# A change to a kernel

A Trainium2 kernel in raw Bass for eight cores. Each change is traced through the code before it is run; then its result is given, and at the end why.

## The inputs

From the reference program:

~~~python
D_MODEL = 1024
BATCH = 4
SEQ = 4096
DEPTH = 2
FOURIER_GROUPS = 4
FOURIER_GROUP_DIM = D_MODEL // 8
FOURIER_WIDTH = FOURIER_GROUPS * FOURIER_GROUP_DIM
DIFF_HEADS = 4
DIFF_QK_DIM = D_MODEL // 16
DIFF_V_DIM = 2 * DIFF_QK_DIM
DIFF_WIDTH = DIFF_HEADS * DIFF_V_DIM
DIFF_QK_WIDTH = DIFF_HEADS * 2 * DIFF_QK_DIM
EVEN_IN_WIDTH = FOURIER_WIDTH + 2 * DIFF_QK_WIDTH + DIFF_WIDTH
EVEN_MIX_WIDTH = FOURIER_WIDTH + DIFF_WIDTH
Q_BLOCK = 128
REL_BUCKETS = 32
REL_MAX_DIST = 128
SGU_CHUNK = 128
SGU_GROUPS = 8
SGU_WIDTH = D_MODEL
SGU_GROUP_DIM = SGU_WIDTH // SGU_GROUPS
D_FF = ((-(-8 * D_MODEL // 3) + 255) // 256) * 256
RMS_EPS = 1e-6
N_EVEN = (DEPTH + 1) // 2
N_ODD = DEPTH // 2
kernel_name = 'hybrid_fourier_diffattn_sgu_encoder'
def setup_inputs(seed: int = 0) -> dict:
    key = jax.random.key(seed)
    ks = jax.random.split(key, 20)
    f32 = jnp.float32
    nrm = lambda k, shape, scale: jax.random.normal(k, shape, f32) * scale
    gain = lambda k, shape: 1.0 + 0.02 * jax.random.normal(k, shape, f32)
    return {
        'x': jax.random.normal(ks[0], (BATCH, SEQ, D_MODEL), f32),
        'rel_bias_table': nrm(ks[1], (REL_BUCKETS, DIFF_HEADS), 0.5),
        'norm_mix_g': gain(ks[2], (DEPTH, D_MODEL)),
        'norm_ffn_g': gain(ks[3], (DEPTH, D_MODEL)),
        'even_w_in': nrm(ks[4], (N_EVEN, D_MODEL, EVEN_IN_WIDTH), D_MODEL ** -0.5),
        'even_w_out': nrm(ks[5], (N_EVEN, EVEN_MIX_WIDTH, D_MODEL), EVEN_MIX_WIDTH ** -0.5),
        'diff_lambda': nrm(ks[6], (N_EVEN, 4, DIFF_QK_DIM), 0.1),
        'diff_subln_g': gain(ks[7], (N_EVEN, DIFF_V_DIM)),
        'odd_w_uv': nrm(ks[8], (N_ODD, D_MODEL, 2 * SGU_WIDTH), D_MODEL ** -0.5),
        'odd_v_norm_g': gain(ks[9], (N_ODD, SGU_WIDTH)),
        'odd_w_s': nrm(ks[10], (N_ODD, SGU_GROUPS, SGU_CHUNK, SGU_CHUNK), SGU_CHUNK ** -0.5),
        'odd_b_s': gain(ks[11], (N_ODD, SGU_GROUPS, SGU_CHUNK)),
        'odd_w_out': nrm(ks[12], (N_ODD, SGU_WIDTH, D_MODEL), SGU_WIDTH ** -0.5),
        'ffn_w1': nrm(ks[13], (DEPTH, D_MODEL, D_FF), D_MODEL ** -0.5),
        'ffn_w3': nrm(ks[14], (DEPTH, D_MODEL, D_FF), D_MODEL ** -0.5),
        'ffn_w2': nrm(ks[15], (DEPTH, D_FF, D_MODEL), D_FF ** -0.5),
        'final_norm_g': gain(ks[16], (D_MODEL,)),
    }
~~~

## The kernel

This version passes the check below. Parts that the changes do not touch are left out, as marked.

~~~python
import math
import numpy as np
import ml_dtypes
from contextlib import ExitStack
import concourse.bass as bass
import concourse.mybir as mybir
from concourse.bass_utils import run_bass_kernel_spmd
F32 = mybir.dt.float32
BF16 = mybir.dt.bfloat16
I32 = mybir.dt.int32
AF = mybir.ActivationFunctionType
ALU = mybir.AluOpType
D = 1024
S = 4096
# ... lines 15 to 37 left out
class KB:
    def __init__(self, nc, es):
        self.nc = nc
        self.es = es
        self.eng = dict(pe=nc.tensor, act=nc.scalar, dve=nc.vector, pool=nc.gpsimd, sp=nc.sync)
        self.esem = {k: es.enter_context(nc.semaphore("e_" + k)) for k in self.eng}
# ... lines 44 to 46 left out
        self.load = dict(act=0.0, dve=0.0)
        self.regions = []
    def tile(self, name, lo, size):
        b = Buf(name)
        b.lo, b.hi = lo, lo + size
        b.over = [o for o in self.regions if o.lo < b.hi and b.lo < o.hi]
        self.regions.append(b)
        return b
    def place(self, lo, size, bufs):
        for b in bufs:
            b.lo, b.hi = lo, lo + size
        over = [o for o in self.regions if o.lo < lo + size and lo < o.hi]
        for b in bufs:
            b.over = over
        self.regions.extend(bufs)
        return bufs
    def retire(self, lo, size):
        self.regions = [o for o in self.regions if not (lo <= o.lo and o.hi <= lo + size)]
    def _wait(self, e, evs):
# ... lines 66 to 74 left out
        for key, (sem, val, _) in best.items():
            self.eng[e].wait_ge(sem, val)
# ... lines 77 to 94 left out
    def acquire(self, e, reads=(), writes=()):
# ... lines 96 to 100 left out
    def op(self, e, fn, reads=(), writes=()):
        self._wait(e, self._deps(reads, writes))
        ev = self._signal(e, fn())
        self._commit(ev, reads, writes)
        return ev
    def group(self, e, fns, reads=(), writes=(), acquire=True):
        if acquire:
            self._wait(e, self._deps(reads, writes))
        inst = None
        for fn in fns:
            inst = fn()
        ev = self._signal(e, inst)
        self._commit(ev, reads, writes)
        return ev
    def dma(self, q, out, in_, reads=(), writes=(), sembuf=None, waw=True):
        deps = self._deps(reads, writes)
        if not waw:
            ws = {id(b.w) for b in writes if b.w is not None}
            deps = [e for e in deps if id(e) not in ws]
        self._wait(q, deps)
        sb = sembuf if sembuf is not None else (writes[0] if writes else reads[0])
        if sb.sem is None:
            sb.key = "d%d" % len(self.dbufs)
            sb.sem = self.es.enter_context(self.nc.semaphore("s_" + sb.key))
            self.dbufs.append(sb)
        sb.cnt += 16
        self.eng[q].dma_start(out=out, in_=in_).then_inc(sb.sem, 16)
        ev = (sb.sem, sb.cnt, sb.key)
        self._commit(ev, reads, writes)
        return ev
    def barrier(self):
        evs = [(self.esem[e], self.ecnt[e], e) for e in self.eng if self.ecnt[e] > 0]
# ... lines 133 to 139 left out
def build():
# ... lines 141 to 144 left out
    w_in_d = din("w_in", [D, 2048])
# ... lines 146 to 167 left out
    with es:
        arena = es.enter_context(nc.sbuf_tensor("arena", [128, 207 * 512], BF16))
        psum = es.enter_context(nc.psum_tensor("psum", [128, 4096], F32))
        k = KB(nc, es)
        def view(off_kib, shape, dt):
            esz = 2 if dt == BF16 else 4
            n = 1
            for s_ in shape[1:]:
                n *= s_
            o = int(off_kib * 512)
            a = arena[:, o:o + n * esz // 2]
            if dt == F32:
                a = a.bitcast(F32)
            if len(shape) == 3:
                a = a.rearrange("p (a b) -> p a b", a=shape[1])
            elif len(shape) == 4:
                a = a.rearrange("p (a b c) -> p a b c", a=shape[1], b=shape[2])
            return a
        def bank(i, n=512):
            return psum[:, i * 512:i * 512 + n]
        def bank_bf(i):
            return psum[:, i * 512:(i + 1) * 512].bitcast(BF16)
        bankB = [Buf("bank%d" % i) for i in range(8)]
# ... lines 191 to 195 left out
        def evac(out, in_, reads, writes, scale=None, n=512, eng=None):
            e = eng or k.pick(0.25 + n / 1000.0)
            if e == "act":
                if scale is None:
                    return k.op("act", lambda: nc.scalar.copy(out=out, in_=in_), reads, writes)
                return k.op("act", lambda: nc.scalar.activation(out=out, in_=in_, func=AF.Copy, scale=float(scale)), reads, writes)
            if scale is None:
                return k.op("dve", lambda: nc.vector.tensor_copy(out=out, in_=in_), reads, writes)
            return k.op("dve", lambda: nc.vector.tensor_scalar(out=out, in0=in_, scalar1=float(scale), scalar2=None, op0=ALU.mult), reads, writes)
        ident = view(200, [128, 128], BF16)
        identf = view(200.25, [128, 128], F32)
        junk = view(201, [128, 1024], BF16)
        junkD = view(206, [128, 128], BF16)
        junkAB = Buf("junkA")
        junkDB = Buf("junkD")
# ... lines 211 to 216 stand in the diff
        gsubB = Buf("gsub")
        lamB = Buf("lam")
        bconstB = Buf("bconst")
        ss_ap = small[:, 0:8]
        rt_ap = small[:, 8:16]
        rstd_ap = small[:, 16:24]
# ... lines 223 to 244 left out
        def newton(st, n, inv_d, emit=None):
            SS, X, Y, T, sB = st
            SS, X, Y, T = SS[:, 0:n], X[:, 0:n], Y[:, 0:n], T[:, 0:n]
# ... lines 248 to 273 left out
        def nt_apply(stY, i, tile, gv, gvB, slot, slotB):
            st, Y = stY
            k.op("dve", lambda: nc.vector.scalar_tensor_tensor(out=slot, in0=hres[:, tile, :], scalar=Y[:, i:i + 1], in1=gv, op0=ALU.mult, op1=ALU.mult),
                 reads=list(hB[tile]) + [st[4], gvB], writes=[slotB])
# ... lines 278 to 290 left out
        def warm_pe(n):
            bi = next_bank()
            k.group("pe", [(lambda: nc.tensor.matmul(bank(bi, 256), lhsT=ident, rhs=warm, start=True, stop=True)) for _ in range(n)],
                    reads=[identB, warmB], writes=[bankB[bi]])
# ... lines 295 to 299 left out
        fT = view(133, [128, 4, 2048], BF16)
        aT = view(149, [128, 4, 2048], BF16)
        wzT = view(104.5, [128, 4, 1024], BF16)
# ... lines 303 to 310 left out
        Wzp = view(177, [128, 8, 512], BF16)
# ... lines 312 to 314 left out
        cheb = view(199, [128, 128], BF16)
        jrev = view(199.25, [128, 128], BF16)
        hnTB = k.place(0, 64, [Buf("hnT%d" % i) for i in range(32)])
        KTB = {h: k.place(64 + 8 * h, 8, [Buf("KT") for _ in range(8)]) for h in range(2)}
        QTB = {}
        QTB[0] = QTB[1] = k.place(80, 8, [Buf("QT") for _ in range(8)])
        VB = {0: k.place(88, 16.25, [Buf("V") for _ in range(16)])}
        onesB = [k.tile("ones0", 88, 16.25)]
        wzTB = k.tile("wzT", 104.5, 8)
# ... lines 324 to 328 left out
        WzpB = k.tile("Wzp", 177, 8)
# ... lines 330 to 332 left out
        constB = k.tile("fconst", 199, 0.5)
# ... lines 334 to 344 left out
                k.dma("sp", xt[g % 2][:, t, :], xv[:, tile_of(4 * g + t), :], reads=gate, writes=[xtB[g % 2][t]])
        k.dma("sp", gvec, gvecs_d[0:1, :].partition_broadcast(128), writes=[gvecB])
        load_x(0)
        for nm, dst, c0 in (("k", wk_s, 1024), ("v", wv_s, 1536), ("q", wq_s, 512)):
# ... lines 349 to 357 left out
        def squares(g):
            st = stat_set()
            for t in range(4):
                sumsq(st, t, xt[g % 2][:, t, :], [xtB[g % 2][t]])
            normY[g] = st
        def rstd(g):
            st = normY[g]
            normY[g] = (st, newton(st, 4, 1.0 / D))
        def apply(n):
            g, t = n // 4, n % 4
            st, Y = normY[g]
            k.op("dve", lambda: nc.vector.scalar_tensor_tensor(out=hn[n % 3], in0=xt[g % 2][:, t, :], scalar=Y[:, t:t + 1], in1=gvec, op0=ALU.mult, op1=ALU.mult),
                 reads=[xtB[g % 2][t], st[4], gvecB], writes=[hnB[n % 3]])
        def do_tr(n):
            if n >= 32:
                return
            tl = tile_of(n)
            bi = next_bank()
            bb = bank_bf(bi)
# ... lines 377 to 383 stand in the diff
                if (n + 2) % 4 == 3 and n // 4 + 2 < 8:
                    load_x(n // 4 + 2)
        squares(0)
        rstd(0)
        apply(0)
        apply(1)
# ... lines 390 to 396 stand in the diff
        def load_lam():
# ... lines 398 to 403 stand in the diff
                                                                op0=ALU.mult, op1=ALU.mult, accum_out=lsum[:, 1:2]), reads=[lamB, smallB], writes=[smallB, junkDB])
            k.op("act", lambda: nc.scalar.activation(out=lexp, in_=lsum, func=AF.Exp), reads=[smallB], writes=[smallB])
            k.op("dve", lambda: nc.vector.tensor_tensor(out=ltmp, in0=lexp[:, 1:2], in1=lexp[:, 0:1], op=ALU.subtract), reads=[smallB], writes=[smallB])
            k.op("dve", lambda: nc.vector.tensor_scalar(out=nlam, in0=ltmp, scalar1=-LAM_INIT0, scalar2=None, op0=ALU.add), reads=[smallB], writes=[smallB])
            k.op("dve", lambda: nc.vector.tensor_scalar(out=gsub, in0=gsub, scalar1=1.0 - LAM_INIT0, scalar2=None, op0=ALU.mult), reads=[gsubB], writes=[gsubB])
        def fold_wz(k0, k1):
# ... lines 410 to 422 stand in the diff
        for g in range(8):
            a1, a2 = pairs[g]
            step = a2 - a1
            own4 = hnT.rearrange("p k (f t c) -> p k f t c", f=2, t=16)
# ... lines 427 to 433 left out
            def proj_k(h):
                bi = next_bank()
                bk = bank(bi)
                k.group("pe", [(lambda kk=kk: nc.tensor.matmul(bk, lhsT=wk_s[:, kk, h * 128:(h + 1) * 128], rhs=own4[:, kk, :, a1:a2 + 1:step, :], start=(kk == 0), stop=(kk == 7)))
                               for kk in range(8)], reads=[wB["k"]] + gB, writes=[bankB[bi]])
                kv = KTh[h].rearrange("p (f t c) -> p f t c", f=2, t=16)[:, :, a1:a2 + 1:step, :]
                evac(kv, bk.rearrange("p (f t c) -> p f t c", f=2, t=2), [bankB[bi]], [KTB[h][g]], eng="act")
            def proj_q():
                bi = next_bank()
                bk = bank(bi)
                fns = []
                for h in range(2):
                    fns += [(lambda kk=kk, h=h: nc.tensor.matmul(bk[:, h * 256:(h + 1) * 256], lhsT=wq_s[:, kk, h * 128:(h + 1) * 128], rhs=own4[:, kk, 0, a1:a2 + 1:step, :], start=(kk == 0), stop=(kk == 7)))
                            for kk in range(8)]
                k.group("pe", fns, reads=[wB["q"]] + gB[0:2], writes=[bankB[bi]])
                qv = QT01.rearrange("p h (t c) -> p h t c", t=16)[:, :, a1:a2 + 1:step, :]
                evac(qv, bk.rearrange("p (h t c) -> p h t c", h=2, t=2), [bankB[bi]], [QTB[0][g]], scale=0.125, eng="act")
            def proj_v(f):
                bi = next_bank()
                bk = bank(bi)
                fns = []
                for t in range(2):
                    tl = 16 * f + pairs[g][t]
                    fns += [(lambda kk=kk, t=t, tl=tl: nc.tensor.matmul(bk[:, t * 256:(t + 1) * 256], lhsT=hnT[:, kk, tl * 128:(tl + 1) * 128], rhs=wv_s[:, kk, :], start=(kk == 0), stop=(kk == 7)))
                            for kk in range(8)]
                k.group("pe", fns, reads=[wB["v"]] + gB[2 * f:2 * f + 2], writes=[bankB[bi]])
                vv = Vp[0][:, 16 * f + a1:16 * f + a2 + 1:step, :, 0:128]
                evac(vv, bk.rearrange("p (t h e) -> p t h e", t=2, h=2), [bankB[bi]], [VB[0][2 * g + f]], eng="act")
# ... lines 462 to 480 left out
            def fold2(a):
# ... lines 482 to 484 left out
                bk = bank(bi)
                fns = [lambda: nc.tensor.matmul(bk, lhsT=jrev, rhs=up1, start=True, stop=(a == 0), skip_group_check=True)]
                rd = [constB, identB, up1B]
# ... lines 488 to 501 left out
                        fold2(a)
            n0 = 4 * (g + 1)
            if g > 0:
# ... lines 505 to 515 stand in the diff
                fold_wz(0, 2)
            do_tr(n0 + 2)
            if g == 7:
                fourier_cols(6)
                even_odd(7)
            proj_v(1)
# ... lines 522 to 528 left out
                fourier_cols(7)
            elif g > 0:
                fourier_cols(g - 1)
# ... lines 532 to 543 stand in the diff
                    if it_.get("pre") is not None:
                        it_["pre"]()
# ... lines 546 to 553 stand in the diff
                    k.acquire("pe", reads=it_["rd"], writes=[bankB[it_["b"]]])
# ... lines 555 to 565 stand in the diff
                    fstate["cur"] = None
                    it_["fin"](it_["b"])
                    if one or not flush:
                        return
                else:
                    for f in fns:
                        f()
# ... lines 573 to 579 stand in the diff
        rowt = view(125, [128, 4, 512], BF16)
        fTB = [k.tile("fT", 133, 16) for _ in range(4)]
        tabB = [k.tile("tabc", 153, 8), k.tile("tabs", 189, 8)]
        rowtB = k.tile("rowt", 125, 4)
        osls = (slice(0, 2048, 4), slice(2, 2048, 4), slice(1, 1024, 2), slice(1025, 2048, 2))
        k.dma("sp", rowt[0:1], rowt_d, writes=[rowtB])
# ... lines 586 to 589 left out
        def dft_item(c, fi):
# ... lines 591 to 593 left out
            T_ = ct if fi < 2 else st_
            fns = [(lambda b, a=a: nc.tensor.matmul(bank(b), lhsT=Zf[:, base + a, l0:l0 + 128], rhs=T_[:, a, :], start=(a == 0), stop=False, skip_group_check=True)) for a in range(8)]
            rd = [tabB[0] if fi < 2 else tabB[1], rowtB, rowB] + ZfB[base:base + 8]
# ... lines 597 to 599 left out
            else:
                rl, rr = (rowd, 2) if fi < 2 else (rowb, 3)
                fns.append(lambda b: nc.tensor.matmul(bank(b), lhsT=rl[0:1, l0:l0 + 128], rhs=rowt[0:1, rr, :], start=False, stop=True, skip_group_check=True))
            if fi == 2:
                rd.append(tabB[0])
                fns += [(lambda b, a=a: nc.tensor.matmul(bank(b)[0:4, :], lhsT=Zf[:, base + a, 256:260], rhs=ct[:, a, :], start=False, stop=False, skip_group_check=True)) for a in range(8)]
                rl2, rr2 = (rowb, c) if c < 2 else (rowd, 2)
# ... lines 607 to 613 stand in the diff
            for fi in (0, 1, 2):
                fq.append(dft_item(c, fi))
            if c < 3:
                fq.append(load_item(lambda c=c: load_tab(c + 1, 0)))
# ... lines 618 to 637 stand in the diff
            for b_ in VB[1]:
                b_.over = [onesB[1]]
        def kq_item(w_, wn, h, dst, dstB, j, scale):
            fns = [(lambda b, kk=kk: nc.tensor.matmul(bank(b), lhsT=w_[:, kk, :], rhs=hnT[:, kk, j * 512:(j + 1) * 512], start=(kk == 0), stop=(kk == 7))) for kk in range(8)]
            it_ = mm_item(fns, hnTB[4 * j:4 * j + 4], None)
            def load():
# ... lines 644 to 647 left out
        def v_item(tp):
            fns = []
            for t in range(2):
                tl = 2 * tp + t
                fns += [(lambda b, kk=kk, t=t, tl=tl: nc.tensor.matmul(bank(b)[:, t * 256:(t + 1) * 256], lhsT=hnT[:, kk, tl * 128:(tl + 1) * 128], rhs=wv23[:, kk, :], start=(kk == 0), stop=(kk == 7)))
                        for kk in range(8)]
            it_ = mm_item(fns, hnTB[2 * tp:2 * tp + 2], None)
            it_["unit"] = 0.5
            def load():
                it_["rd"] = it_["rd"] + [HB["v"]]
            it_["load"] = load
# ... lines 659 to 675 stand in the diff
            KTB[3] = k.place(64, 8, [Buf("KT") for _ in range(8)])
            QTB[3] = k.place(80, 4, [Buf("QT") for _ in range(4)])
        def load_outproj():
# ... lines 679 to 685 stand in the diff
            def comb(fi, half):
# ... lines 687 to 723 stand in the diff
        EB = view(181.25, [128, 1152], F32)
        EBo = view(185.75, [128, 512], F32)
        a_t = view(187.75, [128, 512], BF16)
        Pn = view(197, [128, 1024], BF16)
        PB = [k.tile("P%d" % i, 165 + 2 * i, 2) for i in range(4)]
# ... lines 729 to 731 left out
        EBB = k.tile("EB", 181.25, 4.5)
        EBoB = k.tile("EBo", 185.75, 2)
        a_tB = k.tile("a_t", 187.75, 1)
        ATB = {}
# ... lines 736 to 738 left out
        Lq = [psum[:, 0:1024], psum[:, 1024:2048]]
        iters = [(h_, qc_) for h_ in range(2) for qc_ in range(4)] + [(2, 0), (2, 1), (3, 0), (3, 1), (2, 2), (3, 2), (2, 3), (3, 3)]
        step_of = {it_: 32 * i for i, it_ in enumerate(iters)}
# ... lines 742 to 747 left out
        for qc_ in range(4):
            near_at = {p_: kt_ for kt_, p_ in NEAR_POS[qc_]}
            far = [kt_ for kt_ in range(32) if kt_ not in near_at.values()]
# ... lines 751 to 762 stand in the diff
            sched.setdefault(G, []).append(fn)
        for i_, (h_, qc_) in enumerate(iters):
# ... lines 765 to 778 stand in the diff
            if h < 2:
                return KTB[h][group_of[kt % 16]]
            return KTB[h][kt // 4]
        def qbufs(h, qc):
# ... lines 783 to 789 left out
        def qk(G):
            h, qc = iters[G // 32]
# ... lines 792 to 798 left out
        def softmax_tile(G):
            h, qc = iters[G // 32]
            kt = orders[qc][G % 32]
            pb = G % 4
            i = G % 2
            LBs = [bankB[2 * i], bankB[2 * i + 1]]
            ebB = None
            if kt < 16:
                dl = kt * 128 - qc * 512
                if -255 < dl < 639:
                    eb, ebB = EB[:, 512 - dl:1024 - dl], EBB
                else:
                    col = 3 * h + (1 if dl >= 639 else 0)
# ... lines 812 to 819 stand in the diff
                k.op("act", lambda: nc.scalar.activation(out=Tn.rearrange("p m q -> p (m q)"), in_=Lq[i], func=AF.Exp), reads=LBs, writes=[TnB])
                k.op("dve", lambda: nc.vector.tensor_tensor(out=Pn.rearrange("p (m q) -> p m q", m=2), in0=Tn, in1=eb.unsqueeze(1).to_broadcast([128, 2, 512]), op=ALU.mult),
                     reads=[TnB, ebB], writes=[PnB])
            return ebB is not None
        def av(G, near=False):
            it = G // 32
            h, qc = iters[it]
            pos = G % 32
            kt = orders[qc][pos]
            P_, PB_ = (Pn, PnB) if near else (Pb[G % 4], PB[G % 4])
            rd = [PB_, vbuf(h, kt), onesB[h // 2]]
            def mm(idx):
                c0 = 2048 + (idx // 3) * 512 + (idx % 3) * 129
# ... lines 833 to 851 left out
        def epi_ops(it):
# ... lines 853 to 857 left out
            st = stat_set()
# ... lines 859 to 867 left out
            Y = newton(st, 4, 1.0 / 128, emit=lambda fn: d(fn, [st[4]], [st[4]]))
# ... lines 869 to 872 left out
            def queue_tr():
                fns = [(lambda b, q_=q_: nc.tensor.transpose(out=bank_bf(b)[:, q_ * 128:(q_ + 1) * 128], in_=a_t[:, q_ * 128:(q_ + 1) * 128], identity=ident)) for q_ in range(4)]
                it_ = mm_item(fns, [a_tB, identB], None)
                it_["unit"] = 0.3
                def load():
                    if qc == 0:
                        ATB_r = k.place(149 + 4 * h, 4, [Buf("aT") for _ in range(4)])
                        for q_ in range(4):
                            ATB[(h, q_)] = ATB_r[q_]
                it_["load"] = load
# ... lines 883 to 895 stand in the diff
                op_ = mq.pop(0)
                if op_ is not None:
                    op_()
                n_ -= 1
        hn2 = [view(o_, [128, 1024], BF16) for o_ in (112, 114, 198)]
        gvF = view(100, [128, 1024], F32)
# ... lines 902 to 909 left out
        NX = {}
        w2sem = Buf("w2sem")
        def load_gain(idx):
            k.dma("sp", gvF, gvecs_d[idx:idx + 1, :].partition_broadcast(128), writes=[NX["gvFB"]])
        def load_w13(l, jp, sl):
            cs = slice(jp * 256, (jp + 1) * 256)
            k.dma("pool", w13[sl][:, 0, :, :], w1_d[l][:, cs].rearrange("(k p) c -> p k c", p=128), writes=[NX["w13B"][sl][0]])
# ... lines 917 to 925 stand in the diff
                trd.add(t)
            it_["fin"] = fin
            return it_
        trd = set()
        def ffn0_prep():
            NX["gvFB"] = k.tile("gvF", 100, 4)
            load_gain(1)
            NX["hnTB"] = k.place(84, 16, [Buf("hnT_") for _ in range(8)])
# ... lines 934 to 959 stand in the diff
        for c in range(NC_):
            G = g_now[0] = 2 * c
            near = []
            for g_ in (G, G + 1):
                for fn in sched.pop(g_, ()):
                    fn()
# ... lines 966 to 979 stand in the diff
            if near[0]:
                pend.append(G)
# ... lines 982 to 1004 stand in the diff
            if bank_rr[0] % 2:
                bank_rr[0] += 1
            i = bank_rr[0] % 8
            bank_rr[0] += 2
            return i
        def ffn(l, up_hook=None, pre_down1=None, down1_hook=None, warm_pairs=1):
# ... lines 1011 to 1013 left out
            hnTB_, hn2B = NX["hnTB"], NX["hn2B"]
            pair_ctr = [0]
            w2_next = [0]
            def load_pair():
# ... lines 1018 to 1021 left out
                for _ in range(2):
                    if i >= 1 and w2_next[0] < NJ:
# ... lines 1024 to 1026 left out
                        k.dma("pool", W2[j], w2_d[l][j * 128:(j + 1) * 128, :], writes=[W2B[j]], sembuf=w2sem)
# ... lines 1028 to 1054 left out
            def down(blk, hook=None):
                for t in range(8):
# ... lines 1057 to 1059 left out
                    for half in range(2):
                        bi = next_bank()
                        hs_ = slice(half * 512, (half + 1) * 512)
                        k.group("pe", [(lambda j=j: nc.tensor.matmul(bank(bi), lhsT=GT[:, j, t * 128:(t + 1) * 128], rhs=W2[j][:, hs_], start=(j == 0), stop=(j == NJ - 1)))
                                       for j in range(NJ)], reads=[GTB[j][t // 4] for j in range(NJ)] + W2B, writes=[bankB[bi]])
                        k.op("dve", lambda: nc.vector.tensor_tensor(out=hres[:, tile, hs_], in0=bank(bi), in1=hres[:, tile, hs_], op=ALU.add),
                             reads=[bankB[bi]], writes=[hB[tile][half]])
            box = {}
            def up_hook0(n_):
# ... lines 1069 to 1074 stand in the diff
                if t >= 1:
                    nt_tr(hn2[(t - 1) % 3], hn2B[(t - 1) % 3], t - 1, hnT_, hnTB_)
            up(0, up_hook0)
            down(0, hook1)
            nt_tr(hn2[7 % 3], hn2B[7 % 3], 7, hnT_, hnTB_)
# ... lines 1080 to 1112 left out
        for cb, off in ((0, 148), (1, 160)):
# ... lines 1114 to 1116 left out
        for kk in range(8):
            k.dma("pool", w_o1[kk], w_out1_d[kk * 128:(kk + 1) * 128, :], writes=[w_o1B[kk]], sembuf=w_o1B[0])
# ... lines 1119 to 1138 left out
        hnTB_, hn2B = NX["hnTB"], NX["hn2B"]
# ... lines 1140 to 1234 left out
                k.dma("sp", out_d[tile * 128:(tile + 1) * 128, :], FN["ot"][i], reads=[FN["otB"][i]], writes=[FN["stB"][i]])
        NX["hn2B"][2] = k.tile("hn2c", 198, 2)
# ... lines 1237 to 1241 left out
    half, max_exact = 16, 8
# ... lines 1243 to 1265 left out
    cheb = np.concatenate([np.cos(ang(np.arange(65))), np.sin(ang(np.arange(1, 64)))], axis=1) / math.sqrt(128.0)
# ... lines 1267 to 1270 left out
    return dict(dft=bf(dft), rowt=bf(rowt), cheb=bf(cheb), jrev=bf(jrev))
# ... lines 1272 to 1323 left out
        per_half.append(dict(wown=wown, woth=woth, bconst=bc, **_CONST_CACHE[hf]))
# ... lines 1325 to 1347 left out
~~~

## The check

Each version is built for the chip and then run in the instruction-level simulator with its race detector on. The run must end, and the outputs must be finite and agree with the reference within bounds. A version can fail by a data race, a semaphore race, a deadlock, NaN or inf, wrong values, a read of memory that it has not written, or a refusal by the build. The simulator fills memory that was never written with NaN and refuses most reads of bytes that still belong to an earlier tile. The race detector takes semaphore waits and drains, with what follows from them, as order. Queue order serves between TensorE's matmuls and transposes, except in the row-tile case below; on another engine it does not order a compute instruction's write after an earlier compute instruction's read, whatever the distance. It also counts as data races, when nothing orders them, two engines on one PSUM bank and 32-partition quadrant, reads included; two matmuls from different row tiles of one tiling mode into one bank and quadrant; and two Pool instructions in which different Q7 cores both read or both write the same 16 partitions, the cores being counted from each operand's start partition. A wait on an engine's compute instruction covers its earlier compute instructions. Most reads of SBUF or PSUM bytes last written under another tensor's name are refused, padding included.

## Change 1, to the kernel above

~~~diff
--- before.py
+++ after.py
@@ -211,6 +211,7 @@
         small = view(203, [128, 256], F32)
         gsub = view(204, [128, 128], F32)
         lam_sb = view(204.5, [128, 256], F32)
+        nbias = small[:, 40:44]
         bconst = view(205.5, [128, 12], F32)
         identB = Buf("ident")
         smallB = Buf("small")
@@ -377,7 +378,7 @@
             k.group("pe", [(lambda kk=kk: nc.tensor.transpose(out=bb[:, kk * 128:(kk + 1) * 128], in_=hn[n % 3][:, kk * 128:(kk + 1) * 128], identity=ident))
                            for kk in range(8)], reads=[hnB[n % 3], identB], writes=[bankB[bi]])
             evac(hnT[:, :, tl * 128:(tl + 1) * 128], bb.rearrange("p (a b) -> p a b", a=8), [bankB[bi]], [hnTB[tl]], eng=("act" if n % 2 else "dve"))
-            if n + 2 < 32:
+            if n + 2 < 32 and n not in (2, 3, 6, 7):
                 if (n + 2) % 4 == 0:
                     rstd((n + 2) // 4)
                 apply(n + 2)
@@ -390,7 +391,6 @@
         warm_pe(24)
         do_tr(0)
         do_tr(1)
-        squares(1)
         do_tr(2)
         warm_pe(6)
         do_tr(3)
@@ -398,6 +398,11 @@
             k.dma("sp", lam_sb, lam_d.partition_broadcast(128), writes=[lamB])
             k.dma("sp", gsub, subg_d.partition_broadcast(128), writes=[gsubB])
             k.dma("sp", bconst, bconst_d, writes=[bconstB])
+            for h in range(4):
+                k.op("dve", lambda: nc.vector.tensor_scalar(out=bconst[:, 3 * h:3 * h + 2], in0=bconst[:, 3 * h:3 * h + 2], scalar1=bconst[:, 3 * h + 2:3 * h + 3], scalar2=None, op0=ALU.subtract),
+                     reads=[bconstB], writes=[bconstB])
+                k.op("dve", lambda: nc.vector.tensor_scalar(out=nbias[:, h:h + 1], in0=bconst[:, 3 * h + 2:3 * h + 3], scalar1=-1.0, scalar2=None, op0=ALU.mult),
+                     reads=[bconstB], writes=[bconstB])
             k.op("dve", lambda: nc.vector.scalar_tensor_tensor(out=junkD[:, 0:64], in0=lam_sb[:, 0:64], scalar=1.0, in1=lam_sb[:, 64:128],
                                                                 op0=ALU.mult, op1=ALU.mult, accum_out=lsum[:, 0:1]), reads=[lamB], writes=[smallB, junkDB])
             k.op("dve", lambda: nc.vector.scalar_tensor_tensor(out=junkD[:, 64:128], in0=lam_sb[:, 128:192], scalar=1.0, in1=lam_sb[:, 192:256],
@@ -410,13 +415,12 @@
             for kk in range(k0, k1):
                 bi = next_bank()
                 bk = bank(bi)
-                k.group("pe", [(lambda g=g: nc.tensor.matmul(bk[:, g * 128:(g + 1) * 128], lhsT=wzT[:, g, kk * 128:(kk + 1) * 128], rhs=cheb, start=True, stop=True))
-                               for g in range(4)], reads=[wzTB, constB], writes=[bankB[bi]])
-                bg = bk.rearrange("p (g c) -> p g c", g=4)
-                e = "act" if kk % 2 else "dve"
-                evac(Wzp[:, kk, 0:256].rearrange("p (g c) -> p g c", g=4), bg[:, :, 0:64], [bankB[bi]], [WzpB], eng=e)
-                evac(Wzp[:, kk, 256:260], bg[:, :, 64], [bankB[bi]], [WzpB], eng=e)
-                evac(Wzp[:, kk, 260:512].rearrange("p (g c) -> p g c", g=4), bg[:, :, 65:128], [bankB[bi]], [WzpB], eng=e)
+                fns = []
+                for g in range(4):
+                    for o_, c0, cn in ((64 * g, 0, 64), (256 + g, 64, 1), (260 + 63 * g, 65, 63)):
+                        fns.append(lambda g=g, o_=o_, c0=c0, cn=cn: nc.tensor.matmul(bk[:, o_:o_ + cn], lhsT=wzT[:, g, kk * 128:(kk + 1) * 128], rhs=cheb[:, c0:c0 + cn], start=True, stop=True))
+                k.group("pe", fns, reads=[wzTB, constB], writes=[bankB[bi]])
+                evac(Wzp[:, kk, :], bk, [bankB[bi]], [WzpB], eng="act" if kk % 2 else "dve")
             if k1 == 8:
                 k.op("dve", lambda: nc.vector.memset(Zf[:, :, 260:264], 0.0), writes=ZfB)
         raw_slot = {}
@@ -505,11 +509,34 @@
                 even_odd(g - 1)
             if g == 2:
                 load_lam()
+            if g == 0:
+                proj_k(0)
+                proj_k(1)
+                proj_v(0)
+                proj_v(1)
+                proj_q()
+                squares(1)
+                rstd(1)
+                apply(4)
+                apply(5)
+                warm_pe(12)
+                for t in range(4):
+                    do_tr(4 + t)
+                continue
             proj_k(0)
-            do_tr(n0)
-            proj_k(1)
-            if g + 2 < 8:
-                squares(g + 2)
+            if g == 1:
+                squares(2)
+                rstd(2)
+                apply(8)
+                apply(9)
+                proj_k(1)
+                squares(3)
+                do_tr(8)
+            else:
+                do_tr(n0)
+                proj_k(1)
+                if g + 2 < 8:
+                    squares(g + 2)
             do_tr(n0 + 1)
             proj_v(0)
             if g == 1:
@@ -532,12 +559,13 @@
         def mm_item(fns, rd, fin, load=None):
             return dict(fns=fns, rd=rd, fin=fin, load=load)
         fq = []
-        fstate = dict(cur=None, i=0, credit=0.0, post=None)
-        def pump(rate, flush=False, cap=5, floor=0, one=False):
-            fstate["credit"] = max(min(fstate["credit"] + rate, 12.0), float(floor))
-            room = cap
-            while flush or (fstate["credit"] >= 1.0 and room >= 1):
+        fstate = dict(cur=None, i=0, skip=0, done=0.0)
+        def pump(n, flush=False, one=False):
+            while flush or n >= 1:
                 if fstate["cur"] is None:
+                    if fstate["skip"] > 0 and not flush:
+                        fstate["skip"] -= 1
+                        return
                     if not fq:
                         return
                     it_ = fq.pop(0)
@@ -546,8 +574,7 @@
                     if it_["load"] is not None:
                         it_["load"]()
                     if not it_["fns"]:
-                        if not flush:
-                            fstate["credit"] -= it_.get("cost", 0.0)
+                        fstate["skip"] = it_.get("skip", 0)
                         continue
                     it_["b"] = next_bank() if flush else 7
                     fstate["cur"], fstate["i"] = it_, 0
@@ -555,11 +582,10 @@
                 it_ = fstate["cur"]
                 u_ = it_.get("unit", 1.0)
                 i, n_ = fstate["i"], len(it_["fns"])
-                m_ = n_ - i if flush else min(n_ - i, max(1, int(min(fstate["credit"], room) / u_)))
+                m_ = n_ - i if flush else min(n_ - i, max(1, int(n / u_)))
                 fns = [(lambda f=f: f(it_["b"])) for f in it_["fns"][i:i + m_]]
-                if not flush:
-                    fstate["credit"] -= m_ * u_
-                    room -= m_ * u_
+                n -= m_ * u_
+                fstate["done"] += m_ * u_
                 fstate["i"] = i + m_
                 if fstate["i"] == n_:
                     k.group("pe", fns, reads=it_["rd"], writes=[bankB[it_["b"]]], acquire=False)
@@ -573,7 +599,8 @@
         def force_until(cond):
             n_ = 0
             while not cond():
-                pump(8.0, cap=8)
+                fstate["skip"] = 0
+                pump(8)
                 n_ += 1
                 assert n_ < 2000
         tabs = [view(153, [128, 8, 512], BF16), view(189, [128, 8, 512], BF16)]
@@ -607,7 +634,7 @@
                 fns.append(lambda b: nc.tensor.matmul(bank(b)[0:4, :], lhsT=rl2[0:1, 256:260], rhs=rowt[0:1, rr2, :], start=False, stop=True, skip_group_check=True))
             return mm_item(fns, rd, lambda b: evac(fT[:, fi, osls[c]], bank(b), [bankB[b]], [fTB[fi]], eng="dve"))
         def wait_item(n):
-            return dict(fns=[], rd=[], fin=None, load=None, cost=float(n))
+            return dict(fns=[], rd=[], fin=None, load=None, skip=n)
         def load_item(fn):
             return dict(fns=[], rd=[], fin=None, load=fn)
         for c in range(4):
@@ -618,20 +645,25 @@
             fq.append(dft_item(c, 3))
             if c < 3:
                 fq.append(load_item(lambda c=c: load_tab(c + 1, 1)))
-                fq.append(wait_item(2))
-        wk2 = view(189, [128, 8, 128], BF16)
-        wq2 = view(191, [128, 8, 128], BF16)
-        wv23 = view(193, [128, 8, 256], BF16)
+                fq.append(wait_item(1))
+        wk2 = view(129, [128, 8, 128], BF16)
+        wq2 = view(131, [128, 8, 128], BF16)
+        wv23 = view(189, [128, 8, 256], BF16)
         wk3 = view(163, [128, 8, 128], BF16)
         wq3 = view(161, [128, 8, 128], BF16)
         HB = {}
+        def load_w(nm, dst, off, sz, c0, cn):
+            HB[nm] = k.tile("w" + nm, off, sz)
+            k.dma("pool", dst, w_in_d[:, c0:c0 + cn].rearrange("(k p) c -> p k c", p=128), writes=[HB[nm]])
+        load_w("k2", wk2, 129, 2, 1024 + 256, 128)
+        load_w("q2", wq2, 131, 2, 512 + 256, 128)
+        load_w("k3", wk3, 163, 2, 1024 + 384, 128)
+        load_w("q3", wq3, 161, 2, 512 + 384, 128)
         def load_half_b():
-            for nm, dst, off, sz, c0, cn in (("k2", wk2, 189, 2, 1024 + 256, 128), ("q2", wq2, 191, 2, 512 + 256, 128), ("v", wv23, 193, 4, 1536 + 256, 256),
-                                             ("k3", wk3, 163, 2, 1024 + 384, 128), ("q3", wq3, 161, 2, 512 + 384, 128)):
-                HB[nm] = k.tile("w" + nm, off, sz)
-                k.dma("pool", dst, w_in_d[:, c0:c0 + cn].rearrange("(k p) c -> p k c", p=128), writes=[HB[nm]])
+            load_w("v", wv23, 189, 4, 1536 + 256, 256)
             KTB[2] = k.place(104.5, 8, [Buf("KT") for _ in range(8)])
             QTB[2] = k.place(112.5, 4, [Buf("QT") for _ in range(4)])
+        def place_v23():
             VB[1] = k.place(116.5, 16.25, [Buf("V") for _ in range(16)])
             onesB.append(k.tile("ones1", 116.5, 16.25))
             k.op("dve", lambda: nc.vector.memset(Vp[1][:, :, :, 128:129], 1.0), writes=[onesB[1]])
@@ -659,17 +691,18 @@
             it_["fin"] = lambda b: evac(Vp[1][:, 2 * tp:2 * tp + 2, :, 0:128], bank(b).rearrange("p (t h e) -> p t h e", t=2, h=2), [bankB[b]], [VB[1][tp]], eng="dve")
             return it_
         fq.append(load_item(load_half_b))
-        fq.append(wait_item(10))
         for j in range(4):
             fq.append(kq_item(wq2, "q2", 2, QTh[2], lambda: QTB[2], j, 0.125))
         for j in range(8):
             fq.append(kq_item(wk2, "k2", 2, KTh[2], lambda: KTB[2], j, None))
+        fq.append(load_item(place_v23))
+        for j in range(8):
             fq.append(v_item(2 * j))
             fq.append(v_item(2 * j + 1))
         hres = view(0, [128, 16, 1024], F32)
         w_oa = view(72, [128, 4, 1024], BF16)
         w_of = view(189, [128, 4, 1024], BF16)
-        wfs = [view(48 + 4 * i, [128, 1024], F32) for i in range(4)]
+        wfs = [view(84 + 4 * i, [128, 1024], F32) for i in range(4)]
         OP = {}
         hB = [[Buf("h") for _ in range(2)] for _ in range(16)]
         def start_k3():
@@ -679,7 +712,7 @@
             OP["wa"] = k.tile("w_oa", 72, 8)
             OP["wf"] = k.tile("w_of", 189, 8)
             k.dma("pool", w_oa, w_out0_d[512:1024, :].rearrange("(k p) c -> p k c", p=128), writes=[OP["wa"]])
-            sB = [k.tile("wfs%d" % i, 48 + 4 * i, 4) for i in range(4)]
+            sB = [k.tile("wfs%d" % i, 84 + 4 * i, 4) for i in range(4)]
             def ld(fi):
                 for i in range(2):
                     k.dma("sp", wfs[2 * (fi % 2) + i], wfo_d[i, fi * 128:(fi + 1) * 128, :], writes=[sB[2 * (fi % 2) + i]])
@@ -687,37 +720,48 @@
                 hs_ = slice(half * 512, (half + 1) * 512)
                 k.op("dve", lambda: nc.vector.tensor_tensor(out=w_of[:, fi, hs_], in0=wfs[2 * (fi % 2)][:, hs_], in1=wfs[2 * (fi % 2) + 1][:, hs_], op=(ALU.add if fi < 2 else ALU.subtract)),
                      reads=sB[2 * (fi % 2):2 * (fi % 2) + 2], writes=[OP["wf"]])
-            def ld_res(t):
-                xo = x.rearrange("(n p) d -> p n d", p=128)
-                k.place(4 * t, 4, hB[t])
-                k.dma("sp", hres[:, t, :], xo[:, t, :], writes=hB[t])
             g0 = g_now[0]
             ld(0)
-            at(g0 + 2, lambda: ld(1))
+            ld(1)
             for fi in range(4):
                 for half in range(2):
-                    at(g0 + 16 + 12 * fi + 4 * half, lambda fi=fi, half=half: comb(fi, half))
+                    at(g0 + 10 + 12 * fi + 4 * half, lambda fi=fi, half=half: comb(fi, half))
                 if fi < 2:
-                    at(g0 + 22 + 12 * fi, lambda fi=fi: ld(fi + 2))
-            for t in range(16):
-                at(g0 + (5 + 3 * t if t < 12 else 58 + 3 * (t - 12)), lambda t=t: ld_res(t))
-        def op_item(t, half):
+                    at(g0 + 16 + 12 * fi, lambda fi=fi: ld(fi + 2))
+        def ld_res(t):
+            xo = x.rearrange("(n p) d -> p n d", p=128)
+            k.place(4 * t, 4, hB[t])
+            k.dma("sp", hres[:, t, :], xo[:, t, :], writes=hB[t])
+        def load_residual():
+            for t in range(4):
+                ld_res(t)
+            for t in range(4, 16):
+                at(g_now[0] + 3 * (t - 3), lambda t=t: ld_res(t))
+        opdone = set()
+        def op_item(t, half, part):
             hs_ = slice(half * 512, (half + 1) * 512)
-            fns = [(lambda b, kk=kk: nc.tensor.matmul(bank(b), lhsT=(fT[:, kk, t * 128:(t + 1) * 128] if kk < 4 else aT[:, kk - 4, t * 128:(t + 1) * 128]),
-                                                      rhs=(w_of[:, kk, hs_] if kk < 4 else w_oa[:, kk - 4, hs_]), start=(kk == 0), stop=(kk == 7))) for kk in range(8)]
+            fns = [(lambda b, kk=kk: nc.tensor.matmul(bank(b), lhsT=(fT if part == 0 else aT)[:, kk, t * 128:(t + 1) * 128],
+                                                      rhs=(w_of if part == 0 else w_oa)[:, kk, hs_], start=(kk == 0), stop=(kk == 3))) for kk in range(4)]
             it_ = mm_item(fns, None, None)
             def load():
-                it_["rd"] = fTB + [ATB[(h_, t // 4)] for h_ in range(4)] + [OP["wa"], OP["wf"]]
+                it_["rd"] = fTB + [OP["wf"]] if part == 0 else [ATB[(h_, t // 4)] for h_ in range(4)] + [OP["wa"]]
             it_["load"] = load
-            it_["fin"] = lambda b: k.op("dve", lambda: nc.vector.tensor_tensor(out=hres[:, t, hs_], in0=bank(b), in1=hres[:, t, hs_], op=ALU.add),
-                                        reads=[bankB[b]], writes=[hB[t][half]])
+            def fin(b):
+                k.op("dve", lambda: nc.vector.tensor_tensor(out=hres[:, t, hs_], in0=bank(b), in1=hres[:, t, hs_], op=ALU.add),
+                     reads=[bankB[b]], writes=[hB[t][half]])
+                opdone.add((t, half, part))
+            it_["fin"] = fin
             return it_
         for j in range(4):
             fq.append(kq_item(wq3, "q3", 3, QTh[3], lambda: QTB[3], j, 0.125))
         fq[-4]["pre"] = start_k3
         for j in range(8):
             fq.append(kq_item(wk3, "k3", 3, KTh[3], lambda: KTB[3], j, None))
-        fq.append(load_item(load_outproj))
+        fq.append(load_item(load_residual))
+        fq.append(wait_item(4))
+        for t in range(16):
+            for half in range(2):
+                fq.append(op_item(t, half, 0))
         Pb = [view(165 + 2 * i, [128, 1024], BF16) for i in range(4)]
         Tn = view(173, [128, 2, 512], F32)
         Osb = view(177, [128, 8 * 129], F32)
@@ -751,12 +795,12 @@
             orders.append([near_at[p_] if p_ in near_at else far.pop(0) for p_ in range(32)])
         def load_eb(h):
             k.dma("sp", EB, wown_d[:, h, :], writes=[EBB])
-        def exp_eb():
-            k.op("act", lambda: nc.scalar.activation(out=EB, in_=EB, func=AF.Exp), reads=[EBB], writes=[EBB])
+        def exp_eb(h):
+            k.op("act", lambda: nc.scalar.activation(out=EB, in_=EB, func=AF.Exp, bias=nbias[:, h:h + 1], scale=1.0), reads=[EBB, bconstB], writes=[EBB])
         def load_ebo(h, i_):
             k.dma("sp", EBo, woth_d[:, h, i_, :], writes=[EBoB])
-        def exp_ebo():
-            k.op("act", lambda: nc.scalar.activation(out=EBo, in_=EBo, func=AF.Exp), reads=[EBoB], writes=[EBoB])
+        def exp_ebo(h):
+            k.op("act", lambda: nc.scalar.activation(out=EBo, in_=EBo, func=AF.Exp, bias=nbias[:, h:h + 1], scale=1.0), reads=[EBoB, bconstB], writes=[EBoB])
         sched = {}
         g_now = [0]
         def at(G, fn):
@@ -765,14 +809,15 @@
             if i_ == 0 or iters[i_ - 1][0] != h_:
                 if i_ > 0:
                     at(32 * i_ - 3, lambda h_=h_: load_eb(h_))
-                at(32 * i_ + 6, exp_eb)
+                at(32 * i_ + 6, lambda h_=h_: exp_eb(h_))
         oth_uses = sorted((step_of[(h_, qc_)] + p_, h_, OTH_NEAR[(kt_, qc_)]) for h_ in range(4) for qc_ in (0, 3) for kt_, p_ in NEAR_POS[qc_] if kt_ >= 16)
         prev_ = None
         for G_, h_, i_ in oth_uses:
             if prev_ is not None:
                 at(prev_ + 2, lambda h_=h_, i_=i_: load_ebo(h_, i_))
-            at(max((prev_ or 0) + 8, G_ - 8), exp_ebo)
+            at(max((prev_ or 0) + 8, G_ - 8), lambda h_=h_: exp_ebo(h_))
             prev_ = G_
+        at(step_of[(2, 0)] + 2, load_outproj)
         load_eb(0)
         load_ebo(0, 2)
         def kbuf(h, kt):
@@ -812,8 +857,10 @@
             elif (kt, qc) in OTH_NEAR:
                 eb, ebB = EBo, EBoB
             else:
-                col = 3 * h + 2
-            if ebB is None:
+                col = None
+            if ebB is None and col is None:
+                k.op("act", lambda: nc.scalar.activation(out=Pb[pb], in_=Lq[i], func=AF.Exp), reads=LBs, writes=[PB[pb]])
+            elif ebB is None:
                 k.op("act", lambda: nc.scalar.activation(out=Pb[pb], in_=Lq[i], func=AF.Exp, bias=bconst[:, col:col + 1], scale=1.0),
                      reads=LBs + [bconstB], writes=[PB[pb]])
             else:
@@ -883,13 +930,13 @@
                 it_["fin"] = lambda b: evac(aT[:, h, qc * 512:(qc + 1) * 512], bank_bf(b)[:, 0:512], [bankB[b]], [ATB[(h, qc)]], eng="dve")
                 fq.insert(0, it_)
                 if h == 3:
-                    fq.extend([op_item(t, half) for t in range(4 * qc, 4 * qc + 4) for half in range(2)])
+                    its = [op_item(t, half, 1) for t in range(4 * qc, 4 * qc + 4) for half in range(2)]
                     if qc == 1:
-                        fq.append(load_item(ffn0_prep))
+                        its.append(load_item(ffn0_prep))
+                    fq[1:1] = its
             ops.extend([None] * 6)
             ops.append(queue_tr)
             return ops
-        RATE = 3.3
         NC_ = 256
         def drain(n_):
             while mq and n_ > 0:
@@ -917,9 +964,9 @@
             k.dma("pool", w13[sl][:, 1, :, :], w3_d[l][:, cs].rearrange("(k p) c -> p k c", p=128), writes=[NX["w13B"][sl][1]])
         def place_w13(sl):
             NX.setdefault("w13B", [None, None])[sl] = [k.tile("w1_%d" % sl, w13_off[sl], 4), k.tile("w3_%d" % sl, w13_off[sl] + 4, 4)]
-        def nt_tr_item(i, t):
-            fns = [(lambda b, kk=kk: nc.tensor.transpose(out=bank_bf(b)[:, kk * 128:(kk + 1) * 128], in_=hn2[i][:, kk * 128:(kk + 1) * 128], identity=ident)) for kk in range(8)]
-            it_ = mm_item(fns, [NX["hn2B"][i], identB], None)
+        def nt_tr_item(t):
+            fns = [(lambda b, kk=kk: nc.tensor.transpose(out=bank_bf(b)[:, kk * 128:(kk + 1) * 128], in_=junk[:, kk * 128:(kk + 1) * 128], identity=ident)) for kk in range(8)]
+            it_ = mm_item(fns, [junkAB, identB], None)
             it_["unit"] = 0.25
             def fin(b):
                 evac(hnT_[:, :, t * 128:(t + 1) * 128], bank_bf(b).rearrange("p (a b) -> p a b", a=8), [bankB[b]], [NX["hnTB"][t]], eng="dve")
@@ -934,26 +981,24 @@
             st = stat_set(dedicated=2 + nt_ctr[0] % 2)
             nt_ctr[0] += 1
             g0 = g_now[0]
+            assert all((t, h_, p_) in opdone for t in range(8) for h_ in range(2) for p_ in range(2))
             for i in range(8):
                 at(g0 + 4 + 3 * i, lambda i=i: sumsq(st, i, hres[:, i, :], hB[i]))
             box = {}
             def root():
                 box["Y"] = newton(st, 8, 1.0 / D, emit=lambda fn: mq.append(lambda: k.op("dve", fn, reads=[st[4]], writes=[st[4]])))
             at(g0 + 30, root)
-            g1 = max(g0 + 44, step_of[(3, 3)] + 1)
             def first():
-                NX["hn2B"] = [k.tile("hn2a", 112, 2), k.tile("hn2b", 114, 2)]
                 place_w13(0)
                 load_w13(0, 0, 0)
-            at(g1, first)
+            at(max(g0, step_of[(3, 3)] + 1), first)
             def one(t):
-                drain(1000)
-                if t >= 2:
-                    force_until(lambda: t - 2 in trd)
-                nt_apply((st, box["Y"]), t, t, gvF, NX["gvFB"], hn2[t % 2], NX["hn2B"][t % 2])
-                at(g_now[0] + 2, lambda: fq.insert(0, nt_tr_item(t % 2, t)))
+                if t >= 1:
+                    force_until(lambda: t - 1 in trd)
+                nt_apply((st, box["Y"]), t, t, gvF, NX["gvFB"], junk, junkAB)
+                fq.insert(0, nt_tr_item(t))
             for t in range(8):
-                at(g1 + 1 + 3 * t, lambda t=t: one(t))
+                at(g0 + 48 + 4 * t, lambda t=t: one(t))
         qk(0)
         qk(1)
         pend = []
@@ -966,14 +1011,17 @@
                 near.append(softmax_tile(g_))
             if c + 1 < NC_:
                 if G + 2 == step_of[(2, 0)]:
-                    force_until(lambda: VB[1][15].w is not None and KTB[2][7].w is not None)
+                    force_until(lambda: 1 in VB and VB[1][15].w is not None)
                 if G + 2 == step_of[(3, 0)]:
                     force_until(lambda: 3 in KTB and KTB[3][7].w is not None)
                 qk(G + 2)
                 qk(G + 3)
             first = c % 16 == 0
+            goal = 400.0 * c / 126 if c < 128 else 400.0 + 96.0 * (c - 128) / 31
+            n_ = 4 if c >= 160 or fstate["done"] < goal else 3
             if first:
-                pump(RATE, floor=4)
+                pump(4)
+            n_ += 2 * (1 - len(pend) - (not near[0]))
             for g_ in pend:
                 av(g_, near=True)
             pend = []
@@ -982,23 +1030,22 @@
             else:
                 av(G)
             if not first:
-                pump(RATE)
+                pump(n_)
             assert not near[1]
             av(G + 1)
             if c % 16 == 15:
                 drain(1000)
                 epi0()
                 mq.extend([None] * 3 + epi_ops(c // 16))
-            drain(2 if near[0] else 4)
+            drain(3)
         while sched:
             g_ = min(sched)
             g_now[0] = g_
             for fn in sched.pop(g_):
                 fn()
         place_w13(1)
-        NX["hn2B"].append(k.tile("hn2c", 198, 2))
-        while fq or fstate["cur"] is not None:
-            pump(0, flush=True, one=True)
+        NX["hn2B"] = [k.tile("hn2a", 112, 2), k.tile("hn2b", 114, 2), k.tile("hn2c", 198, 2)]
+        force_until(lambda: len(trd) == 8)
         drain(1000)
         npair = NJ // 2
         def next_pair():
@@ -1069,6 +1116,7 @@
                 if up_hook is not None:
                     up_hook(n_)
                 if n_ == 24:
+                    assert not fq and fstate["cur"] is None
                     box["st"] = nt_stats(list(range(8, 16)))
             def hook1(t):
                 nt_apply(box["st"], t, 8 + t, gvF, NX["gvFB"], hn2[t % 3], hn2B[t % 3])
~~~

### Trace

1. Hunks in order.
   - `nbias = small[:, 40:44]` is new.
   - `do_tr` drops the inner apply for n = 2, 3, 6, 7, and `squares(1)` moves later.
   - `load_lam` rebases `bconst` and writes `nbias`.
   - `fold_wz` issues 12 matmuls and one evacuation per kk.
   - Projection groups g = 0 and 1 are reordered.
   - `pump` is rewritten with `skip` and `done`.
   - wk2/wq2 move to 129 and 131 KiB, wv23 to 189. `place_v23` is split out.
   - wfs moves to 84..100 KiB. `load_outproj` is timed at G=258.
   - `op_item` is split into parts 0 and 1.
   - The exp calls take `nbias`, and far other-half tiles take no bias.
   - `nt_tr_item` and `one` use `junk`, and `one` loses `drain(1000)`.
   - The main loop uses `drain(3)`. The flush of `fq` becomes `force_until(lambda: len(trd) == 8)`.

2. hn slots. `do_tr(2)` and `do_tr(3)` read slots 2 and 0. Then `apply(4)` and `apply(5)` write slots 1 and 2, and `do_tr(4)` applies 6 into slot 0. At g=1, `apply(8)` and `apply(9)` fill slots 2 and 0, and `do_tr(8)` applies 10 into slot 1. `load_x(2)` hung on n=1 and `load_x(3)` on n=5, and neither is excluded. `rstd(3)` comes at n=10, after `squares(3)`. Every tile is applied once.

3. `fold_wz`. Columns 64g..64g+63, 256+g, and 260+63g up to 511 tile the bank exactly. Does a later `start=True` harm earlier columns? The Trainium skill's PSUM page states that only bits are cleared, not data, and nothing here accumulates. Correct.

4. Bias. Columns 0 and 1 become b−b2, and near tiles use exp(w−b2). Far other-half tiles use exp with no bias. Each head is scaled by one constant exp(−b2), which normalisation removes. The DVE ops all read and write `bconstB`, so `_deps` supplies the waits. Whether columns 40..43 of `small` are free lies in omitted lines.

5. Placement of wk2/wq2 against Vp[1] at 116.5..132.75. `load_item(place_v23)` pops only when `cur` is None, after the last k2 item has been committed. `onesB[1]`'s memset waits over the overlapping regions, and the V writes depend on it. That overlap is ordered.

6. wfs at 84..100 overlaps head 1's Q (84..88) and VB[0] (88..104.25). `load_outproj` runs at c=129. The last `av` of head 1, even when deferred in `pend`, is emitted by c=128. The tiles are tracked, so the DMAs wait. Combs run at G=268..308, that is c≤154. `ld(2)` at 274 follows comb(0) at 268 and 272.

7. Residual loads against part 0. `load_residual` at chunk c0 loads t=0..3, and t=15 follows at G+36, about c0+18. Items start after skip 4 at 2 chunks per t or more, so t=15 comes near c0+35 or later. No item precedes its load. `ffn0_prep`'s assert needs part 0 for t<8 (64 units). k3 is forced complete at c=159, those 64 units are issued by about c=188, and the 32 units inserted for (3,0) follow by about c=200. The assert should hold.

8. `junk` as transpose source. Does a `sumsq` intervene between `nt_apply` and its transpose? The prep's `sumsq` calls end at g0+25, `one(0)` is at g0+48, and the next stats come at n_==24, after the transposes. Each `one(t)` forces t−1 into `trd`. The epilogue's scratch is in omitted lines.

9. The removed `drain(1000)` in `one`. `root` calls `newton(... emit=lambda fn: mq.append(...))`, so the ops that produce `box["Y"]` are only queued, and the call returns the AP at once. The old `one` drained `mq` before `nt_apply`. What now guarantees this? Only `drain(3)` per chunk and `drain(1000)` when c % 16 == 15.

10. Timing. Let L be the `mq` length of one epilogue: 3 Nones, the body, 6 Nones and `queue_tr`. Iteration 11 is (3,1), and its epilogue is queued at c=191, so `queue_tr` drains at about c=190+L/3. `fq` then holds the 1.2-unit transpose and 8 items of 4 units, and `pump` returns at each finished item: chunk A=191+L/3 does the transpose, and the 8 items need at least 8 chunks. `ffn0_prep` runs at about 199+L/3 or later. With 199+L/3, `root` at g0+30 is chunk 214+L/3, and `one(0)` at g0+48 is chunk 223+L/3.

11. The queue ahead of the Newton ops. The (2,3) iteration is index 14, ending at c=239, so that is not the one in front. Iteration 13 ends at c=223, where `drain(1000)` runs and a further L entries are queued. They last until the end of chunk 222+L/3. Newton ops appended at 214+L/3 > 223 stand behind them, so if `one(0)`, which runs from `sched` before that chunk's drain, does come at 223+L/3, none has been emitted.

12. Exceptions, on these figures. If L ≤ 27, `root` falls at or before c=223 and the flush there emits the Newton ops. If L ≥ 49, `queue_tr` is flushed at c=207, prep lands near c=216 and `one(0)` at c=240, just after the c=239 flush. For 28..48 the read precedes the writes on these figures. The epilogue body is partly omitted. It has 10 fixed entries, a four-column Newton, and normalise, combine, square-sum and gain work. A total near 35 to 45 is likely but not printed. The pace of near tiles shifts the figures later.

13. Effect. `nt_apply((st, box["Y"]), ...)` reads Y of dedicated set 2 or 3. `_deps` waits only on `st[4]`'s last emitted writer, the `sumsq`. If nothing wrote Y before, its bytes hold NaN, and `nt_apply` reads them.

14. Tail. `force_until(len(trd)==8)` precedes `drain(1000)`. Could `queue_tr` of (3,3) leave `fq` items with nobody pumping? The new assert at n_==24 would stop the build. The body of `up` is omitted, so whether it pumps is unseen.

15. Weighing. Placement, bias, slots and residual order close on printed lines. The Newton queue has no closing line: correctness rests on a chunk count that, on the figures above, comes out wrong for likely lengths. The expected first failure is the read of an unwritten Y. Confidence is moderate, since L and the stat layout are omitted.

Verdict before the run: it produces NaN or inf (chance of passing: 46 in 100).

### Result

The version passed the check. It also gave the right result on a Trainium2 chip.

## Why change 1 passed

A near version failed with a data race:

~~~text
RaceCondition: Single-core race (core 0)
READ(arena) without proper synchronization with prior op WRITE(arena) which is DVE instruction #376, but this READ is only synchronized with DVE instructions through #375.
Prior Instruction I-4710 : DVE Memset out=[dt.bfloat16@arena_set+59776:[[105984, 128], [130, 64]]] mode=Const constant=16256  update:S[e_dve]++1
Current Instruction I-4714 :  PE Matmult out=[dt.float32@psum_set+3584:[[4096, 128], [1, 512]]] in=[dt.bfloat16@arena_set:[[105984, 128], [1, 512]], dt.bfloat16@arena_set+67072:[[105984, 128], [1, 128]]] start_tensor_calc=True stop_tensor_calc=False tile_size=(128, 128) tile_position=(0, 0) 
~~~

From that version to this one:

~~~diff
--- before.py
+++ after.py
@@ -664,4 +664,5 @@
             KTB[2] = k.place(104.5, 8, [Buf("KT") for _ in range(8)])
             QTB[2] = k.place(112.5, 4, [Buf("QT") for _ in range(4)])
+        def place_v23():
             VB[1] = k.place(116.5, 16.25, [Buf("V") for _ in range(16)])
             onesB.append(k.tile("ones1", 116.5, 16.25))
@@ -695,4 +696,5 @@
         for j in range(8):
             fq.append(kq_item(wk2, "k2", 2, KTh[2], lambda: KTB[2], j, None))
+        fq.append(load_item(place_v23))
         for j in range(8):
             fq.append(v_item(2 * j))
@@ -1010,5 +1012,5 @@
             if c + 1 < NC_:
                 if G + 2 == step_of[(2, 0)]:
-                    force_until(lambda: VB[1][15].w is not None and KTB[2][7].w is not None)
+                    force_until(lambda: 1 in VB and VB[1][15].w is not None)
                 if G + 2 == step_of[(3, 0)]:
                     force_until(lambda: 3 in KTB and KTB[3][7].w is not None)
~~~

The delicate place is where wk2 and wq2 now sit: they start at 129 and 131 KiB, 2 KiB each, and overlap Vp[1] at 116.5 to 132.75 KiB. `place_v23` writes the ones column there, so it must come after every use of those weights. `fq.append(load_item(place_v23))` stands behind all q2 and k2 items, and `pump` pops it only when `cur` is None, after the last k2 `k.group` has been committed. `k.tile("ones1", ...)` picks up the overlapping regions, so the memset should wait for those reads; the body of `_deps` is not printed.

The near version placed V inside `load_half_b`, ahead of the q2 items. Its message names both sides. The memset starts at element 59776 (116.75 KiB), and with step 130 and count 64 it ends at 67966. The matmul reads 128 weights from element 67072, which is 131 KiB, wq2. Memset element 57 falls at 67186, inside that read. The read is ordered only through DVE #375, the memset is #376. Ordering alone would not have saved the weights: seven of the memset's elements lie in wq2.

The rule comes from the message: a PE read needs a wait that covers the DVE write. The later placement also explains `1 in VB` in `force_until`, since that key may not exist yet.

The trace in hindsight. Step 5 examined the right overlap and closed it correctly, though without the addresses or the `1 in VB` guard. The forecast went wrong in steps 11 to 13, which took the earliest figures of step 10 as the real ones. "A total near 35 to 45 is likely but not printed" was an estimate of L, and NaN followed only from that estimate together with those figures. The trace's own formula gives only the earliest chunks: prep at about 199+L/3, `root` at 214+L/3, `one(0)` at 223+L/3, with flushes at c=207, 223 and 239; `pump` returns at each finished item and has only 2 units in the chunk after a near tile, so the real ones come later. It leaves safe ranges, L up to 27 and L from 49, nothing printed excludes either, and a `one(0)` pushed behind the flush at c=239 is safe for lengths between them too. Only 10 entries of L are printed, three leading Nones, six trailing Nones and `queue_tr`. An unprinted count cannot carry a failure verdict, so step 15 should have weighed this as an open risk. Step 15 also says that bias closes on printed lines, while step 4 had left the use of columns 40..43 of `small` to omitted lines. The clean run makes it likely that the Newton ops come before `one(0)`, but does not show whether a safe L or the later pace does it. Step 14 likewise left an open question; the assert `not fq and fstate["cur"] is None` at n_==24 did not fire in the build.

To carry over. When weights are moved into bytes that a later tile will fill, convert the first write and the last read to addresses and confirm that the write is emitted after that read with a tracked dependency. A failure that needs a queue length that is not printed is a risk, not a finding.
